# A change to a kernel

A Trainium2 kernel in Tile. Each change is traced through the code before it is run; then its result is given, and at the end why.

## The inputs

From the reference program:

~~~python
D_MODEL = 1024
BATCH = 1
SEQ = 256
DEPTH = 1
MLA_HEADS = 8
MLA_Q_LORA = 384
MLA_KV_LORA = 256
MLA_DN = 64
MLA_DR = 32
MLA_DV = 64
ROPE_THETA = 10000.0
Q_BLOCK = 128
SSM_HEADS = 16
SSM_HEAD_DIM = 64
SSM_D_INNER = SSM_HEADS * SSM_HEAD_DIM
SSM_GROUPS = 4
SSM_STATE = 64
SSM_CONV = 5
SSM_CHUNK = 128
SSM_CONV_DIM = SSM_D_INNER + 2 * SSM_GROUPS * SSM_STATE
CNV_CH = 512
CNV_WIDTH = 31
N_EXPERTS = 32
TOP_K = 4
D_FF = 1024
SWIGLU_LIMIT = 7.0
SWIGLU_ALPHA = 1.702
MOE_BLOCK = 128
DN_ALPHA = (2 * DEPTH) ** 0.25
DN_BETA = (8 * DEPTH) ** -0.25
IN_SIZES = (MLA_Q_LORA, MLA_KV_LORA, MLA_DR,
            SSM_D_INNER, SSM_CONV_DIM, 2 * SSM_HEADS,
            CNV_CH, CNV_CH,
            3 * D_MODEL)
N_IN = sum(IN_SIZES)
kernel_name = "hybrid_mla_ssd_conformer_moe_deepnorm"
~~~

The reference program's inputs, by name, type and shape:

~~~text
x: float32 [1, 256, 1024]
w_in: float32 [1, 1024, 7360]
b_in: float32 [1, 7360]
mla_q_norm: float32 [1, 384]
mla_kv_norm: float32 [1, 256]
mla_w_uq: float32 [1, 384, 768]
mla_w_ukv: float32 [1, 256, 1024]
w_br_attn: float32 [1, 512, 1024]
ssm_conv_w: float32 [1, 5, 1536]
ssm_conv_b: float32 [1, 1536]
ssm_dt_bias: float32 [1, 2, 16]
ssm_a_log: float32 [1, 2, 16]
ssm_d: float32 [1, 16]
ssm_norm: float32 [1, 1024]
w_br_ssm: float32 [1, 1024, 1024]
cnv_dw_w: float32 [1, 31, 512]
cnv_dw_b: float32 [1, 512]
cnv_ln_g: float32 [1, 512]
cnv_ln_b: float32 [1, 512]
w_br_conv: float32 [1, 512, 1024]
b_br_conv: float32 [1, 1024]
w_out: float32 [1, 1024, 1024]
ln1_g: float32 [1, 1024]
ln1_b: float32 [1, 1024]
router_w: float32 [1, 1024, 32]
router_b: float32 [1, 32]
moe_w_gate_up: float32 [1, 32, 1024, 2048]
moe_b_gate_up: float32 [1, 32, 2048]
moe_w_down: float32 [1, 32, 1024, 1024]
moe_b_down: float32 [1, 32, 1024]
ln2_g: float32 [1, 1024]
ln2_b: float32 [1, 1024]
~~~

## The kernel

This version passes the check below. Parts that the changes do not touch are left out, as marked.

~~~python
from contextlib import ExitStack
import numpy as np
import concourse.bass as bass
import concourse.tile as tile
from concourse import mybir
from concourse._compat import with_exitstack
F32 = mybir.dt.float32
F32R = mybir.dt.float32r
I32 = mybir.dt.int32
U32 = mybir.dt.uint32
AF = mybir.ActivationFunctionType
ALU = mybir.AluOpType
AX = mybir.AxisListType
PSUM = bass.MemoryType.PSUM
P = 128
D = 1024
S = 256
KT = D // P
# ... lines 19 to 22 left out
NE = 32
FF = 1024
CAP = 64
TINY = 32
TOP = CAP + TINY
# ... lines 28 to 30 left out
RSQRT_SEED = float(0x5F3759DF)
# ... lines 32 to 38 left out
MANUAL = {mybir.EngineType.PE}
# ... lines 40 to 54 left out
def _plan():
    blocks, phase = [], {}
    r = np.arange
    def proj(off):
        cols = off + r(P) if np.isscalar(off) else off
        for kt in range(KT):
# ... lines 61 to 106 left out
VEC = {}
# ... lines 108 to 118 left out
def _consts():
    cols = [[], []]
    n = [0, 0]
    def add(name, a, part=0):
        a = np.asarray(a, np.float32)
        CST[name] = (part, n[part], a.shape[1])
        n[part] += a.shape[1]
# ... lines 126 to 128 left out
    add("ones", np.ones((P, P)))
# ... lines 130 to 140 left out
    add("iota_s", np.broadcast_to(np.arange(1, P + 1), (P, P)))
    e, n_ = np.arange(2 * NE) // 2, np.arange(2 * NE) % 2
    add("sel", (((p[:, None] // NE) % 2) == n_) & (p[:, None] % NE == e))
    slot = np.stack([p % CAP, p % TINY, p % TINY + CAP, p + TOP, p + TOP + P], 1) + 1
    add("slot", slot)
# ... lines 146 to 148 left out
def tile_trunk(ctx, tc, xT_d, xn_d, wf_d, vec_d, row_d, rw_d, cst_d, cst2_d, rope_d, ln1_d, ln2_d,
               bgu_d, bdn_d, wgu_d, wdn_d, out_d):
    nc = tc.nc
    V, A, T, PO = nc.vector, nc.scalar, nc.tensor, nc.gpsimd
# ... lines 153 to 155 left out
    def mm(name, shape=None):
        return psp.tile(shape or [P, 512], F32, tag="mm", name=name, bufs=4)
    def sm(name, shape=None):
        return psp.tile(shape or [P, 512], F32, tag="sm", name=name, bufs=4)
    cst = [p0.tile(list(CONSTS.shape), F32, name="cst"), None]
    def C(name, a=0, b=None):
        i, o, w = CST[name]
        return cst[i][:, o + a:o + (w if b is None else b)]
    def W(name, i):
        o, _ = VEC[name]
# ... lines 166 to 170 left out
    def slot(n, name, shape, dt=F32):
        return rings[n].tile(shape, dt, tag=f"r{n}", name=name, bufs=1)
    def open_ring(name, lo, hi):
        pool = ctx.enter_context(tc.tile_pool(name=name, bufs=1, side="right", reuse_waits="tile"))
        rings.update({n: pool for n in range(lo, hi)})
    open_ring("ring", 0, NR[0])
    wps, frs, xhs, mix, early = [ExitStack() for _ in range(5)]
# ... lines 178 to 181 left out
    m0 = early.enter_context(tc.tile_pool(name="m0", bufs=1, side="right"))
    vec = wp.tile([P, NV], F32, name="vec")
    xraw = slot(0, "xraw", [P, KT, S])
    xh = fx.tile([P, KT, S], F32R, name="xh")
    xl = fx.tile([P, KT, S], F32R, name="xl")
# ... lines 187 to 190 left out
    def unit(u):
        if u not in units:
# ... lines 193 to 197 left out
            for a in range(0, UB, n):
                b = slice(a, a + n)
                A.copy(h[:, b], raw[:, b])
# ... lines 201 to 218 left out
    for q in range(4):
        sl = slice(2 * q, 2 * q + 2)
        nc.sync.dma_start(xraw[:, sl], xT_d[:, sl])
        A.copy(xh[:, sl], xraw[:, sl])
# ... lines 223 to 225 left out
    cst[1] = m1.tile(list(CONSTS2.shape), F32, name="cst2")
# ... lines 227 to 235 left out
    def acc3(ps, nk, mh, ml):
        for k in range(nk):
            wh, wl = nxt()
            T.matmul(ps, wh, mh(k), start=(k == 0), stop=False)
            T.matmul(ps, wh, ml(k), start=False, stop=False)
            T.matmul(ps, wl, mh(k), start=False, stop=(k == nk - 1))
    def rsqrt(r, v, t):
        V.tensor_scalar(r.bitcast(I32), v.bitcast(I32), -0.5, RSQRT_SEED, op0=ALU.mult, op1=ALU.add)
        for _ in range(3):
# ... lines 245 to 247 left out
    def proj(name):
        ps = mm(name, [P, S])
        acc3(ps, KT, lambda k: xh[:, k], lambda k: xl[:, k])
        return ps
    def split(dst_h, dst_l, src):
        A.copy(dst_h, src)
        last["dve"] = V.tensor_sub(dst_l, src, dst_h.bitcast(F32))
    nh = sum(VEC["clb"])
# ... lines 256 to 262 left out
    def tmp(name, shape=None, tag="t1", bufs=4, dt=F32, pool=None):
        return (pool or m1).tile(shape or [P, S], dt, tag=tag, name=name, bufs=bufs)
    ups, cpr = slot(5, "ups", [P, 4 * (S + 30) + 2 * S]), None
# ... lines 266 to 268 left out
    cbc = slot(6, "cbc", [P, 8, S])
# ... lines 270 to 274 left out
    xs = slot(7, "xs", [P, 8, S])
    sz = slot(8, "sz", [P, 8, S])
    vkt = slot(4, "vkt", [P, 6 * S])
    vt = vkt[:, 0:4 * S].rearrange("p (c n) -> p c n", c=2)
    krr, tab = vkt[:, 4 * S:5 * S], vkt[:, 5 * S:6 * S]
    qts = slot(2, "qts", [P, 4, 2, S])
    kts = slot(3, "kts", [P, 4, 2, S])
# ... lines 282 to 290 left out
    def colsum(name, t):
        ps = sm(name, [P, 2])
        for c in range(2):
            T.matmul(ps[:, c:c + 1], t[:, c * P:(c + 1) * P], C("ones", 0, 1), start=True, stop=True)
        return ps
    def fold(name, src):
        t = tmp(name)
        V.tensor_reduce(t, src.rearrange("p c n -> p n c"), axis=AX.X, op=ALU.add)
        return t
    def spread(name, col):
        ps = sm(name, [P, S])
        for c in range(2):
            T.matmul(ps[:, c * P:(c + 1) * P], col[:, c:c + 1].to_broadcast([P, P]), C("ident"),
                     start=True, stop=True)
        return ps
    def rstd(name, ps, n, eps):
        w = m1.tile([P, 3, 2], F32, tag="rst", name=name + "w", bufs=4)
        V.tensor_scalar(w[:, 0], ps, 1.0 / n, eps, op0=ALU.mult, op1=ALU.add)
        rsqrt(w[:, 1], w[:, 0], w[:, 2])
        return w[:, 1]
    def do_cnv(c):
        pa = proj(f"pa{c}")
        at = tmp(f"cav{c}")
        A.activation(at, pa, AF.Identity, bias=W("b_a", c), scale=1.0)
        yield
        pg = proj(f"pg{c}")
        th = tmp(f"cth{c}")
        A.activation(th, pg, AF.Tanh, bias=W("b_g", c), scale=0.5)
# ... lines 319 to 338 left out
        V.scalar_tensor_tensor(dst, th, 1.0, acc, op0=ALU.add, op1=ALU.mult)
    def do_dt(_):
        sc = m0
        pdt = sm("pdt", [P, 2, NE])
        for c in range(2):
            T.transpose(pdt[:, c], dts[0][64:96, c * P:(c + 1) * P], C("ident")[64:96, 64:96])
        dtb = row[:, 0:NE]
        dtr = sc.tile([P, 2, NE], F32, name="dtr")
        V.tensor_tensor(dtr, pdt, dtb.unsqueeze(1).to_broadcast([P, 2, NE]), op=ALU.add)
        ee = sc.tile([P, 2, NE], F32, name="ee")
        A.activation(ee, dtr, AF.Abs)
        A.activation(ee, ee, AF.Exp, scale=-1.0)
        sv = sc.tile([P, 2, NE], F32, name="sv")
# ... lines 352 to 354 left out
        zz = sc.tile([P, 2, NE], F32, name="zz")
        V.tensor_mul(zz, sv, sv)
        qq = sc.tile([P, 2, NE], F32, name="qq")
# ... lines 358 to 360 left out
        V.scalar_tensor_tensor(qq, qq, 1.0, sv, op0=ALU.add, op1=ALU.mult)
        V.tensor_scalar(dtr, dtr, 0.0, 0.5, op0=ALU.max, op1=ALU.mult)
        V.tensor_add(dtv, dtr, qq)
        V.tensor_scalar_mul(dtv, dtv, 2.0)
        na = sc.tile([P, NE], F32, name="na")
# ... lines 366 to 368 left out
        A.copy(selr, C("addm", 0, NE))
        yield
        r2s = []
        for c in range(2):
            pr = sm(f"pr{c}", [P, 2, 16])
            for dr in range(2):
                m = (("slf", "uf"), ("ub", "slb"))[dr][c]
                T.matmul(pr[:, dr], C(m), av[:, c, dr * 16:dr * 16 + 16], start=True, stop=True)
# ... lines 377 to 379 left out
            r2 = sc.tile([P, 2, NE], F32, name=f"r2{c}")
# ... lines 381 to 383 left out
        for c, r2 in enumerate(r2s):
            prt = sm(f"prT{c}", [64, P])
            T.transpose(prt, r2.rearrange("p a e -> p (a e)"), C("ident"))
            cs = slice(c * P, (c + 1) * P)
            A.copy(csT[:, cs], prt)
# ... lines 389 to 392 left out
    def do_kr(_):
# ... lines 394 to 399 left out
        pkk = sm("pkk", [P, S])
        T.matmul(pkk, C("addm")[0:64], kro[0:64], start=True, stop=True)
        A.copy(krr, pkk)
    def do_cqn(_):
        parts = ((0, 3, "qn"), (3, 2, "kvn"))
        sqs = slot(1, "csq", [P, 5, S])
        A.activation(sqs, cq, AF.Square)
        sums = [fold(f"c{lo}f", sqs[:, lo:lo + n]) for lo, n, _ in parts]
        yield
        ws = [rstd(f"c{lo}", colsum(f"c{lo}s", t), n * P, 1e-6) for (lo, n, _), t in zip(parts, sums)]
        yield
        rs = [spread(f"c{lo}r", w) for (lo, _, _), w in zip(parts, ws)]
        for (lo, n, gn), r in zip(parts, rs):
            for t in range(n):
                V.scalar_tensor_tensor(cq[:, lo + t], cq[:, lo + t], W(gn, t), r, op0=ALU.mult, op1=ALU.mult)
                split(cqh[:, lo + t], cql[:, lo + t], cq[:, lo + t])
    def do_z(t):
        pz = proj(f"pz{t}")
        th = tmp(f"zth{t}")
        A.activation(th, pz, AF.Tanh, bias=W("b_z", t), scale=0.5)
        zv = tmp(f"zv{t}")
        A.activation(zv, pz, AF.Identity, bias=W("b_z", t), scale=0.5)
        V.scalar_tensor_tensor(sz[:, t], th, 1.0, zv, op0=ALU.add, op1=ALU.mult)
    def do_v(_):
        pv = [mm(f"pv{c}") for c in range(2)]
# ... lines 425 to 432 left out
        for c in range(2):
            A.copy(vt[:, c], pv[c])
    def do_qk(j):
        for i in range(2):
            pq = mm(f"pq{j}{i}", [P, S])
            acc3(pq, 3, lambda k: cqh[:, k], lambda k: cql[:, k])
            n_, r_ = (slice(0, 64), slice(64, 128)) if i == 0 else (slice(64, 128), slice(0, 64))
            A.copy(qts[n_, j, i], pq[n_])
            V.tensor_mul(qts[r_, j, i], pq[r_], tab[r_])
            A.copy(kts[r_, j, i], krr[r_])
        pkn = mm(f"pkn{j}", [P, S])
        acc3(pkn, 2, lambda k: cqh[:, 3 + k], lambda k: cql[:, 3 + k])
        A.copy(kts[0:64, j, 0], pkn[0:64])
        A.copy(kts[64:128, j, 1], pkn[64:128])
    def do_att(j):
        qt, kt_ = qts[:, j], kts[:, j]
        if j == 0:
            att["pe"] = slot(0, "pe", [P, 4, 2, S])
            att["pt"] = slot(1, "pt", [P, 2, 2, 2, S])
        pes = []
        pscs = [mm(f"psc{j}{qb}", [P, 2, S]) for qb in range(2)]
# ... lines 454 to 471 left out
        for qb, pe in enumerate(pes):
            ptp = mm(f"ptp{j}{qb}", [P, 2, 2, P])
            for i in range(2):
                for kb in range(2):
                    T.transpose(ptp[:, i, kb], pe[:, i, kb * P:(kb + 1) * P], C("ident"))
            A.copy(pt_[:, :, :, qb * P:(qb + 1) * P], ptp)
        yield
        po = mm(f"po{j}", [P, S])
# ... lines 480 to 485 left out
    def do_mid(_):
        early.close()
        m2s.append(mix.enter_context(tc.tile_pool(name="m2", bufs=1, side="right", reuse_waits="tile")))
    def do_ssd(g):
        m2 = m2s[0]
        cb = tmp(f"cb{g}", [P, 6, P], tag="cb", bufs=1, pool=m2)
        gp_ = slice((g % 2) * 64, (g % 2) * 64 + 64)
        for s in range(2):
            pcb = sm(f"pcb{g}{s}", [P, S])
            T.matmul(pcb, bmat[gp_, g // 2, s * P:(s + 1) * P], cmat[gp_, g // 2], start=True, stop=True)
            dg = pcb[:, s * P:(s + 1) * P]
            V.tensor_mul(cb[:, s], dg, C("uf"))
            V.tensor_mul(cb[:, 2 + s], dg, C("ub"))
            A.copy(cb[:, 4 + s], pcb[:, (1 - s) * P:(2 - s) * P])
        xd = tmp(f"xd{g}", [P, 2, 2, 256], tag="xd", bufs=1, pool=m2)
        for c in range(2):
            ptx = sm(f"ptx{g}{c}", [P, 256])
            for i in range(2):
                T.transpose(ptx[:, i * P:(i + 1) * P], xs[:, 2 * g + i, c * P:(c + 1) * P], C("ident"))
# ... lines 505 to 510 left out
        for dr in range(2):
            yield
            src_c, far = dr, 1 - dr
            fs = slice(far * P, (far + 1) * P)
# ... lines 515 to 517 left out
            for hh in range(2):
                pb = sm(f"pcs{g}{dr}{hh}", [P, 2, S])
# ... lines 520 to 537 left out
        py = sm(f"py{g}", [P, 2, S])
        for pr_ in range(2):
            for n_, (dr, full) in enumerate(((0, True), (1, True), (0, False), (1, False))):
# ... lines 541 to 568 left out
    def do_conf(_):
# ... lines 570 to 576 left out
        V.tensor_tensor(cacc, cacc, rm.unsqueeze(1).to_broadcast([P, 4, S]), op=ALU.subtract)
# ... lines 578 to 584 left out
        V.tensor_tensor(cacc, cacc, r.unsqueeze(1).to_broadcast([P, 4, S]), op=ALU.mult)
# ... lines 586 to 592 left out
    def do_g(d):
        for key in ("gc", "ga", "gs"):
            pg = proj(f"pg_{key}{d}")
            th = fr.tile([P, S], F32, tag="gth", name=f"th_{key}{d}", bufs=3 * NAHEAD)
            A.activation(th, pg, AF.Tanh, bias=W("b_" + key, d), scale=0.5)
# ... lines 598 to 601 left out
    def do_br(d):
        yc = gths["gc", d]
        pc = sm(f"ybc{d}", [P, S])
        acc3(pc, 4, lambda k: cvh[:, k], lambda k: cvl[:, k])
        V.scalar_tensor_tensor(yc, pc, W("bbc", d), yc, op0=ALU.add, op1=ALU.mult)
        for key, hh, ll, n in (("ga", oth, otl, 4), ("gs", ssh, ssl, 8)):
            yield
            th = gths[key, d]
            pb = sm(f"yb_{key}{d}", [P, S])
# ... lines 611 to 623 left out
    def ring_tile(name, n=None):
# ... lines 625 to 627 left out
        return slot(SLOTS[n % NR[4]], f"ew{n}_{name}", [P, 2048])
    def do_pre(n):
        e, u = divmod(n, 12)
        assert n == nload[0]
        t = ring_tile(f"{e}_{u}")
# ... lines 633 to 638 left out
    def load(e, u, n=None):
        if (e, u) in pre:
            return pre.pop((e, u))
        t = ring_tile(f"{e}_{u}", n)
# ... lines 643 to 651 left out
    live = {}
# ... lines 653 to 658 left out
    with tc.manual_schedule(engines=MANUAL):
# ... lines 660 to 662 left out
    lnp = ctx.enter_context(tc.tile_pool(name="lnp", bufs=1, side="right"))
    rw = lnp.tile([P, KT, NE], F32, name="rw")
    bgu_t = lnp.tile([P, 1024], F32R, name="bgu_t")
    bdn_t = lnp.tile([P, 512], F32R, name="bdn_t")
    rcs = lnp.tile([P, 2, NE], F32, name="rcs")
    lnr = lnp.tile([16, P], F32, name="lnr")
    lgb = lnp.tile([P, 2, KT], F32, name="lgb")
    V.tensor_copy(lgb.rearrange("p i k -> p (i k)"), vec[:, VEC["lng"][0]:VEC["lng"][0] + 2 * KT])
# ... lines 671 to 680 left out
    def biases():
        for t_, d_, n in ((bgu_t, bgu_d, 1024), (bdn_t, bdn_d, 512)):
            b_ = wp.tile([P, UB, P], F32, tag="raw", name=f"bst{n}", bufs=3).rearrange("p b n -> p (b n)")[:, 0:n]
            nc.sync.dma_start(b_, d_)
            A.copy(t_, b_)
            V.tensor_sub(t_[64:128], b_[64:128], t_[64:128].bitcast(F32))
    def router_weights():
        w2 = fr.tile([P, S], F32, tag="gth", name="rwb", bufs=3 * NAHEAD).rearrange("p (k e) -> p k e", k=KT)
        V.tensor_tensor(w2, rw, lgb[:, 1].unsqueeze(2).to_broadcast([P, KT, NE]), op=ALU.mult)
        V.tensor_reduce(rcs[:, 1], w2.rearrange("p k e -> p e k"), axis=AX.X, op=ALU.add)
        V.tensor_tensor(rw, rw, lgb[:, 0].unsqueeze(2).to_broadcast([P, KT, NE]), op=ALU.mult)
        V.tensor_reduce(rcs[:, 0], rw.rearrange("p k e -> p e k"), axis=AX.X, op=ALU.add)
        ps = sm("prcs", [P, 2, NE])
        T.matmul(ps, C("ones"), rcs, start=True, stop=True)
        V.tensor_copy(rcs, ps)
# ... lines 696 to 698 left out
    with tc.manual_schedule(engines=MANUAL):
        for n_, (kind, i) in enumerate(ORDER[N_MIX + 1:], N_MIX + 1):
            advance(kind, i)
            if kind == "g" and all(k != "g" for k, _ in ORDER[n_ + 1:]):
# ... lines 703 to 713 left out
    pw = [[sm(f"pw{c}{n}") for n in range(2)] for c in range(2)]
    held = []
    def out(group, c, ns):
        for kk, wh, wl in group:
            for i, (st, mv) in enumerate(((mxh, wh), (mxh, wl), (mxl, wh))):
# ... lines 719 to 721 left out
    with tc.manual_schedule(engines=MANUAL):
# ... lines 723 to 727 left out
                        last["sp"] = nc.sync.dma_start(xn[:, c], xn_d[c * P:(c + 1) * P])
                    A.mul(xn[:, c], xn[:, c], DN_ALPHA)
            if k < 5:
                for c in range(2):
                    out(held, c, (0, 1))
                held = []
    def ln_steps(mv, st):
        r, v, t = mv[:, 3:4], mv[:, 1:2], mv[:, 2:3]
        steps = [lambda: V.bn_aggr(mv[:, 0:2], st), lambda: V.tensor_scalar_add(v, v, 1e-5),
                 lambda: V.tensor_scalar(r.bitcast(I32), v.bitcast(I32), -0.5, RSQRT_SEED,
                                         op0=ALU.mult, op1=ALU.add)]
        for _ in range(3):
            steps += [lambda: V.tensor_mul(t, r, v),
                      lambda: V.scalar_tensor_tensor(t, t, -0.5, r, op0=ALU.mult, op1=ALU.mult),
                      lambda: V.scalar_tensor_tensor(r, t, 1.5, r, op0=ALU.add, op1=ALU.mult)]
        return steps
    def zip_run(*lists):
        for i in range(max(map(len, lists))):
            for l in lists:
                if i < len(l):
                    l[i]()
    while extra:
        with tc.issue_after(last["sp"].ins):
            last["sp"] = extra.pop(0)()
    wps.close()
    open_ring("ring4", NR[3], NR[4])
    do_pre(NR[3])
    while extra:
        extra.pop(0)()
    mo = ctx.enter_context(tc.tile_pool(name="mo", bufs=1, reuse_waits="tile"))
    nh_, nl_ = [t.rearrange("p (c n) -> p c n", c=2) for t in hi_lo("n")]
    acc = xn
    x1t = [mo.tile([P, KT, P], F32, tag="xg", name=f"x1t{c}", bufs=2) for c in range(2)]
    raw = mo.tile([P, D], F32, name="rawx")
    xgx = raw.rearrange("p (k n) -> p k n", k=KT)
    blt = mo.tile([P, NE, 2], F32R, name="blt")
    Gm = [mo.tile([P, NE], F32, name=f"Gm{c}") for c in range(2)]
# ... lines 765 to 770 stand in the diff
    ch = chain.enter_context(tc.tile_pool(name="ch", bufs=1, reuse_waits="tile"))
    pl, prk = [None, None], [None, None]
    Pm = [ch.tile([P, NE], F32, name=f"Pm{c}") for c in range(2)]
    eq = [ch.tile([P, 4, NE], F32, name=f"eq{c}") for c in range(2)]
    v8 = [ch.tile([P, 8], F32, name=f"v8{c}") for c in range(2)]
    nrm = ch.tile([P, 2, D], F32, name="nrm")
    def residual(c, n):
        ns = slice(n * 512, (n + 1) * 512)
        V.scalar_tensor_tensor(xn[:, c, ns], pw[c][n], 0.5, xn[:, c, ns], op0=ALU.mult, op1=ALU.add)
    def bns(c, n):
        V.bn_stats(lnv[c][1][:, n], xn[:, c, n * 512:(n + 1) * 512])
    def ln_row(i):
        pb = bank(i, f"lnr{i}", [P, 4, P])
        for k in range(4):
            r = i * 4 + k
            T.matmul(pb[:, k], C("ident")[0:16, r:r + 1].to_broadcast([16, P]), lnr, start=True, stop=True)
        return pb.rearrange("p a b -> p (a b)")
    def turn(c):
        for hf in range(2):
            ptp = mm(f"x1tp{c}{hf}", [P, 4, P])
            for k in range(4):
                kk = hf * 4 + k
                T.transpose(ptp[:, k], xn[:, c, kk * P:(kk + 1) * P], C("ident"))
            A.copy(x1t[c][:, hf * 4:hf * 4 + 4], ptp)
    def raw_logits(c, ks=range(KT)):
        if pl[c] is None:
            pl[c] = sm(f"plg{c}", [P, NE])
        for k in ks:
            T.matmul(pl[c], x1t[c][:, k], rw[:, k], start=(k == 0), stop=(k == KT - 1))
    def norm(c):
        mv = lnv[c][0]
        V.scalar_tensor_tensor(mv[:, 4:5], mv[:, 0:1], -1.0, mv[:, 3:4], op0=ALU.mult, op1=ALU.mult)
        for dst in (nh_, nrm):
            A.activation(dst[:, c], xn[:, c], AF.Identity, bias=mv[:, 4:5], scale=mv[:, 3:4])
    def low(c, n, eng):
        h = slice(n * 512, (n + 1) * 512)
        eng.tensor_tensor(nl_[:, c, h], nrm[:, c, h], nh_[:, c, h].bitcast(F32), op=ALU.subtract)
    def choose(c):
# ... lines 809 to 812 left out
        return [
# ... lines 814 to 818 left out
            lambda: V.tensor_tensor(eq[c], C("iota_e").unsqueeze(1).to_broadcast([P, 4, NE]),
                                    f8[:, 0:4].unsqueeze(2).to_broadcast([P, 4, NE]), op=ALU.is_equal),
            lambda: V.tensor_reduce(Pm[c], eq[c].rearrange("p k e -> p e k"), axis=AX.X, op=ALU.add)]
    def ranks(c):
        if c == 0:
            prk[0] = sm("prk0", [P, NE])
        T.matmul(prk[c], C("uf"), Pm[c], start=(c == 0), stop=True)
        if c == 0:
            prk[1] = sm("prk1", [P, NE])
            T.matmul(prk[1], C("ones"), Pm[0], start=True, stop=False)
# ... lines 829 to 836 left out
        V.tensor_tensor(gq, eq[c], ge.unsqueeze(2).to_broadcast([P, 4, NE]), op=ALU.mult)
        V.tensor_reduce(Gm[c], gq.rearrange("p k e -> p e k"), axis=AX.X, op=ALU.add)
    def onehot(dst, c, e0):
        V.tensor_tensor(dst[:, c], C("iota_s", 0, CAP).unsqueeze(1).to_broadcast([P, 2, CAP]),
                        rank[c][:, e0:e0 + 2].unsqueeze(2).to_broadcast([P, 2, CAP]), op=ALU.is_equal)
    def gather(pg, c, oh, parts=(0, 1)):
        for i in parts:
            src = (nh_, nl_)[i]
            for hf in range(2):
                T.matmul(pg[hf], oh, src[:, c, hf * 512:(hf + 1) * 512],
                         start=(c == 0 and i == 0), stop=(c == 1 and i == 1))
    def xcopy(dst, src, k):
        if k % 2:
            V.tensor_scalar(dst, src, lgb[:, 0, k:k + 1], lgb[:, 1, k:k + 1], op0=ALU.mult, op1=ALU.add)
        else:
            A.activation(dst, src, AF.Identity, scale=lgb[:, 0, k:k + 1], bias=lgb[:, 1, k:k + 1])
    def spread_rows(dst, src, name):
        for hf in range(2):
            pT = sm(f"pgt{name}{hf}", [P, 4, P])
            for k in range(4):
                T.transpose(pT[:, k], src(4 * hf + k), C("ident"))
            for k in range(4):
                xcopy(dst[:, 4 * hf + k], pT[:, k], 4 * hf + k)
    def rowk(k):
        return raw[:, k * P:(k + 1) * P]
    def pair(oh, c):
        return oh[:, c].rearrange("p r s -> p (r s)")
    def bias_lhs(e):
        bl = mo.tile([P, 2, CAP], F32R, tag="bl", name=f"bl{e}", bufs=2)
        V.tensor_copy(bl, blt[:, e].bitcast(F32).unsqueeze(2).to_broadcast([P, 2, CAP]))
        return bl.rearrange("p a b -> p (a b)")
    PO.memset(rankT.bitcast(F32), 0.0)
    with tc.manual_schedule():
        def part(c, n):
            out(held, c, (n,))
        def stats(c, n):
            residual(c, n)
            bns(c, n)
        l0, l1 = [ln_steps(*lnv[c]) for c in range(2)]
        out(held[:2], 0, (0, 1))
        for n in range(2):
            out(held[2:], 0, (n,))
            stats(0, n)
        part(1, 0)
        zip_run(l0, [lambda: None] * 2 + [lambda: residual(1, 0), lambda: None, lambda: None, lambda: bns(1, 0)])
        turn(0)
        part(1, 1)
        raw_logits(0, range(0, 4))
        stats(1, 1)
        turn(1)
        norm(0)
        raw_logits(0, range(4, KT))
        zip_run(l1, [lambda: None] * 5 + choose(0))
        norm(1)
        for n in range(2):
            low(0, n, PO)
        low(1, 0, PO)
        raw_logits(1)
        xg0 = mo.tile([P, KT, P], F32, tag="xg", name="xg0", bufs=2)
        lnt = ch.tile([P, 2, D], F32, name="lnt")
        for i in range(2):
            nc.sync.dma_start(lnt[:, i], ln1_d[i].partition_broadcast(P))
        ranks(0)
        zip_run(choose(1), [lambda: None, lambda: V.tensor_mul(rank[0], Pm[0], prk[0]),
                            lambda: onehot(ohp[0], 0, 0)])
        pg = [mm(f"pgx0{hf}") for hf in range(2)]
        gather(pg, 0, pair(ohp[0], 0), (0,))
        ranks(1)
        gather(pg, 0, pair(ohp[0], 0), (1,))
        V.tensor_mul(rank[1], Pm[1], prk[1])
# ... lines 907 to 912 stand in the diff
        gather(pg, 1, pair(ohp[0], 1))
        A.copy(raw[:, 0:512], pg[0])
        V.tensor_copy(raw[:, 512:D], pg[1])
        A.copy(blt.rearrange("p e n -> p (e n)"), C("sel"))
        bl0 = bias_lhs(0)
        spread_rows(xg0, rowk, "0")
        prt = sm("prt", [NE, 2, P])
        for c in range(2):
            T.transpose(prt[:, c], rank[c], C("ident"))
        A.mul(lnt, lnt, DN_ALPHA)
        gates(0)
        gates(1)
        last["ch"] = V.tensor_copy(cmx[96:P], cmx[96:P])
        A.copy(rankT[0:NE], prt.rearrange("e c t -> e (c t)"))
        A.copy(idr, C("ident"))
        for c in range(2):
            PO.tensor_tensor(acc[:, c], nrm[:, c], lnt[:, 0], op=ALU.mult)
            PO.tensor_tensor(acc[:, c], acc[:, c], lnt[:, 1], op=ALU.add)
    chain.close()
    ex = ctx.enter_context(tc.tile_pool(name="ex", bufs=1, reuse_waits="tile"))
    psums.close()
    pse = ctx.enter_context(tc.tile_pool(name="pse", bufs=1, space=PSUM))
# ... lines 935 to 941 stand in the diff
        gv = ex.tile([P, 256], F32, tag="gv", name=f"gv{name}", bufs=2)
        V.tensor_scalar_min(gv, ps[:, 0:256], LIMIT)
        sg = ex.tile([P, 256], F32, tag="sg", name=f"sg{name}", bufs=2)
        A.activation(sg, gv, AF.Tanh, scale=0.5 * SIG_ALPHA)
        uv = ex.tile([P, 256], F32, tag="uv", name=f"uv{name}", bufs=2)
        V.tensor_scalar(uv, ps[:, 256:512], LIMIT, -LIMIT, op0=ALU.min, op1=ALU.max)
        V.scalar_tensor_tensor(gv, sg, 1.0, gv, op0=ALU.add, op1=ALU.mult)
        V.scalar_tensor_tensor(uv, uv, 1.0, gv, op0=ALU.add, op1=ALU.mult)
        return uv
    def turned(uv, name, pT=None):
        if pT is None:
            pT = sm(f"pT{name}", [P, 2, P])
        for j in range(2):
            T.transpose(pT[:, j], uv[:, j * P:(j + 1) * P], C("ident"))
        hT = ex.tile([P, 2, P], F32, tag="hT", name=f"hT{name}", bufs=4)
        A.activation(hT, pT, AF.Copy, scale=0.5)
        return hT
    def gate_slots(lhs, e, name):
        pgs = sm(f"pgs{name}", [P, 1])
        for c in range(2):
            l = lhs(c).bitcast(F32)
            n = l.shape[-1]
            for h in range(P // n):
                T.matmul(pgs[h * n:(h + 1) * n], l, Gm[c][:, e:e + 1], start=(c == 0), stop=(c == 1))
        gsl = ex.tile([P, 1], F32, tag="gsl", name=f"gsl{name}", bufs=2)
        V.tensor_copy(gsl, pgs)
        return gsl
# ... lines 969 to 975 stand in the diff
    def scatter(pos, c, sc, ys, start=True):
        for i, y in enumerate(ys):
            for n in range(2):
                r = slice(n * 64, (n + 1) * 64)
                T.matmul(pos[n], sc[r, c * P:(c + 1) * P], y[r], start=(start and i == 0), stop=(i == 1))
    def add(c, n, po):
        dst = acc[:, c, n * 512:(n + 1) * 512]
        V.tensor_add(dst, dst, po)
    def flush(prev):
        if prev:
            e, sc, yh, yl = prev
            for c in range(2):
                pos = [sm(f"pos{e}{c}{n}") for n in range(2)]
# ... lines 989 to 1079 stand in the diff
            V.tensor_scalar(oh[:, c], C("iota_s"), rank[c][:, e:e + 1], -float(TOP + part * P),
                            op0=ALU.subtract, op1=ALU.is_equal)
        return oh
    def heavy_gather(e, part, ohx):
        nm = f"{e}h{part}"
        pg = [sm(f"pgx{nm}{hf}") for hf in range(2)]
        for c in range(2):
            gather(pg, c, ohx[:, c])
        rows = []
        for i in range(4):
            r = ex.tile([P, 256], F32, tag=("gv", "uv")[i % 2], name=f"raw{nm}{i}", bufs=2)
            (V.tensor_copy if i % 2 else A.copy)(r, pg[i // 2][:, i % 2 * 256:(i % 2 + 1) * 256])
            rows.append(r)
        spread_rows(xgx, lambda k: rows[k // 2][:, k % 2 * P:(k % 2 + 1) * P], nm)
    def heavy(e, part, wt, cur):
        nm = f"{e}h{part}"
        ohx = heavy_onehot(e, part)
        heavy_gather(e, part, ohx)
        bls = [blt[:, e, n:n + 1].to_broadcast([P, P]) for n in range(2)]
        qs = [(h, q) for q in range(2) for h in range(2)]
        ps = {hq: bank(i, f"pGU{nm}{hq[0]}{hq[1]}") for i, hq in enumerate(qs)}
        for h, q in qs:
            T.matmul(ps[h, q], bls[h], bgu_t[:, q * 512:(q + 1) * 512], start=True, stop=False)
        for k in range(KT):
            for h, q in qs:
                T.matmul(ps[h, q].rearrange("p (g n) -> p g n", g=2), xgx[:, k], quarter(wt[k], h, q),
                         start=False, stop=(k == KT - 1))
        gsl = gate_slots(lambda c: ohx[:, c], e, nm)
        _, sc, yh, yl = cur
        scatter_lhs(e, 3 + part, sc, nm)
        hT = {hq: turned(swiglu(ps[hq], f"{nm}_{hq[0]}{hq[1]}"), f"{nm}_{hq[0]}{hq[1]}") for hq in qs}
        for n in range(2):
            pY = bank(n, f"pY{nm}{n}")
            T.matmul(pY, bls[n], bdn_t, start=True, stop=False)
            for b in range(2):
                for h in range(2):
                    for j in range(2):
                        T.matmul(pY, hT[h, b][:, j], wt[KT + 2 * b + h][:, j, n * 512:(n + 1) * 512],
                                 start=False, stop=(b == 1 and h == 1 and j == 1))
            weigh(pY, gsl, yh, yl)
            for c in range(2):
                po = sm(f"pos{nm}{c}{n}")
                for i, y in enumerate((yh, yl)):
                    T.matmul(po, sc[:, c * P:(c + 1) * P], y, start=(i == 0), stop=(i == 1))
                add(c, n, po)
    parked = (ex.tile([P, S], F32R, name="sc"), ex.tile([P, 512], F32R, name="yh"),
              ex.tile([P, 512], F32R, name="yl"))
    ENG = mybir.EngineType
    ALL = (ENG.PE, ENG.Activation, ENG.DVE, ENG.Pool, ENG.SP)
# ... lines 1129 to 1134 stand in the diff
        more = e // 2 + 1 < NE // 2
        if e % 2 == 0:
            oh, xg = ohn, xgn
            if more:
                ohn = mo.tile([P, 2, 2, CAP], F32R, tag="ohp", name=f"ohp{e + 2}", bufs=2)
                xgn = mo.tile([P, KT, P], F32, tag="xg", name=f"xg{e + 2}", bufs=2)
                with tc.issue_after(last["ch"].ins):
                    for c in range(2):
                        onehot(ohn, c, e + 2)
        def fill(arm, e=e, more=more):
            if more and e % 2 == 0:
                pg = [sm(f"pgx{e}{arm}{hf}") for hf in range(2)]
                for c in range(2):
                    gather(pg, c, pair(ohn, c))
                A.copy(raw[:, 0:512], pg[0])
                V.tensor_copy(raw[:, 512:D], pg[1])
            elif more:
                spread_rows(xgn, rowk, f"{e}{arm}")
        wt = [load(e, u) for u in range(12)]
        bl = nbl
        if e + 1 < NE:
            nbl = bias_lhs(e + 1)
        if e == NE - 1:
            flush(prev)
            prev = None
            free = [nload[0] + i for i in range(4)]
            with tc.If(count(NE, ALL) > TOP):
                for x in range(NE):
                    with tc.If(count(x, ALL) > TOP):
# ... lines 1164 to 1179 stand in the diff
        st2 = ex.tile([P, 2, 2, 6], F32, name="st2")
        _, sc, yh, yl = prev
        pz = [[None, None], [None, None]]
        def total(c):
            for n in range(2):
                pz[c][n] = sm(f"pz{c}{n}")
                if c == 0:
                    T.matmul(pz[c][n], C("ident"), acc[:, c, n * 512:(n + 1) * 512], start=True, stop=False)
            scatter(pz[c], c, sc, (yh, yl), start=(c == 1))
        def add1(n):
            dst = acc[:, 1, n * 512:(n + 1) * 512]
            V.tensor_add(dst, dst, pz[1][n])
            pz[1][n] = dst
        def bns2(c, n):
            V.bn_stats(st2[:, c, n], pz[c][n])
        def finish(c):
            yo, mv = acc[:, c], mv2[:, c]
            mean, rs = mv[:, 0:1], mv[:, 3:4]
            lo, hi = slice(0, 512), slice(512, D)
            def scaled(n, q):
                A.activation(yo[:, q], pz[c][n], AF.Identity, bias=mv[:, 4:5], scale=rs)
                V.tensor_tensor(yo[:, q], yo[:, q], lg[n], op=ALU.mult)
            def low1():
                if c:
                    V.scalar_tensor_tensor(yo[:, lo], yo[:, lo], mean, lg[0], op0=ALU.subtract, op1=ALU.mult)
                else:
                    scaled(0, lo)
            def high():
                scaled(1, hi)
                for i in range(2):
                    q = slice(512 + i * 256, 768 + i * 256)
                    PO.tensor_tensor(yo[:, q], yo[:, q], lb[i], op=ALU.add)
            def low2():
                if c:
                    V.scalar_tensor_tensor(yo[:, lo], yo[:, lo], rs, lg[2], op0=ALU.mult, op1=ALU.add)
                else:
                    V.tensor_tensor(yo[:, lo], yo[:, lo], lg[2], op=ALU.add)
            def store():
                for q in (lo, hi):
                    nc.sync.dma_start(out_d[c * P:(c + 1) * P, q], yo[:, q])
            return low1, high, low2, store
        total(0)
        total(1)
        lg = [ln_row(i) for i in range(4)]
        lb = [ex.tile([P, 256], F32, tag="hT", name=f"lb{i}", bufs=4) for i in range(2)]
        for i in range(2):
            A.copy(lb[i], lg[3][:, i * 256:(i + 1) * 256])
# ... lines 1227 to 1243 left out
def pack(inputs):
    f = {k: np.asarray(v) for k, v in inputs.items()}
    x = f["x"][0]
    src = {k: f[k][0] for k in ("w_in", "mla_w_uq", "mla_w_ukv", "w_br_attn", "w_br_ssm", "w_br_conv", "w_out")}
    wf = np.zeros((NU * UB, P, P), np.float32)
    for i, (name, k0, cols) in enumerate(BLOCKS):
        wf[i] = src[name][k0:k0 + P][:, cols]
# ... lines 1251 to 1281 left out
    kp = lambda a: a.reshape(KT, P, -1).transpose(1, 0, 2)
# ... lines 1283 to 1292 left out
def kernel(**inputs):
# ... lines 1294 to 1298 left out
    for name in _INS:
        a = packed[name]
        arrays[f"in_{name}_dram"] = a
        args.append(nc.dram_tensor(f"in_{name}_dram", a.shape, mybir.dt.from_np(a.dtype), kind="ExternalInput").ap())
# ... lines 1303 to 1307 left out
~~~

## The check

Each version is built for the chip and then run in the instruction-level simulator with its race detector on. The run must end, and the outputs must be finite and agree with the reference within bounds. A version can fail by a data race, a semaphore race, a deadlock, NaN or inf, wrong values, a read of memory that it has not written, or a refusal by the build. The simulator fills memory that was never written with NaN and refuses most reads of bytes that still belong to an earlier tile. Tile gives a tile its slot at its first write; tiles of one tag take their slots in the order in which the code first writes them, while other ready work may be reordered; a deadlock over slots is found when the kernel is built. The race detector takes semaphore waits and drains, with what follows from them, as order. Queue order serves between TensorE's matmuls and transposes, except in the row-tile case below; on another engine it does not order a compute instruction's write after an earlier compute instruction's read, whatever the distance. It also counts as data races, when nothing orders them, two engines on one PSUM bank and 32-partition quadrant, reads included; two matmuls from different row tiles of one tiling mode into one bank and quadrant; and two Pool instructions in which different Q7 cores both read or both write the same 16 partitions, the cores being counted from each operand's start partition. A wait on an engine's compute instruction covers its earlier compute instructions. Most reads of SBUF or PSUM bytes last written under another tensor's name are refused, padding included.

## Change 1, to the kernel above

~~~diff
--- before.py
+++ after.py
@@ -765,6 +765,8 @@
     rank = [mo.tile([P, NE], F32, name=f"rank{c}") for c in range(2)]
     rankT = mo.tile([P, S], F32R, name="rankT")
     cnt = mo.tile([P, NE + 1], I32, name="cnt")
+    flag = mo.tile([P, 3, NE], I32, name="flag")
+    base = mo.tile([P, NE], F32, name="base")
     idr = mo.tile([P, P], F32R, name="idr")
     ohp = [mo.tile([P, 2, 2, CAP], F32R, tag="ohp", name=f"ohp{t}", bufs=2) for t in range(1)]
     chain = ExitStack()
@@ -907,6 +909,13 @@
         onehot(ohp[0], 1, 0)
         low(1, 1, V)
         V.tensor_copy(cnt[96:P, 0:NE], prk[1][96:P])
+        pn = mm("pn", [P, NE])
+        for c in range(2):
+            T.matmul(pn, C("ones"), Pm[c], start=(c == 0), stop=(c == 1))
+        V.tensor_scalar(base, pn, float(CAP), float(CAP), op0=ALU.is_gt, op1=ALU.mult)
+        V.tensor_scalar(flag[:, 0], pn, float(TINY), None, op0=ALU.is_gt)
+        V.tensor_scalar(flag[:, 1], pn, float(CAP), None, op0=ALU.is_gt)
+        V.scalar_tensor_tensor(flag[:, 2], pn, float(TINY), flag[:, 1], op0=ALU.is_le, op1=ALU.add)
         cmx = ch.tile([P, 1], F32, name="cmx")
         V.tensor_reduce(cmx[96:P], prk[1][96:P], axis=AX.X, op=ALU.max)
         V.tensor_copy(cnt[96:P, NE:NE + 1], cmx[96:P])
@@ -935,7 +944,7 @@
     def bank(i, name, shape=None):
         return pse.tile(shape or [P, 512], F32, tag=f"g{i}", name=name, bufs=1)
     def sm(name, shape=None):
-        return pse.tile(shape or [P, 512], F32, tag="sm", name=name, bufs=4)
+        return pse.tile(shape or [P, 512], F32, tag="sm", name=name, bufs=3)
     def quarter(w, h, q):
         return w.rearrange("p (g n) -> p g n", g=2)[:, :, h * 512 + q * 256:h * 512 + (q + 1) * 256]
     def swiglu(ps, name):
@@ -969,7 +978,10 @@
     def scatter_lhs(e, slot_, sc, name):
         pbr = sm(f"pbr{name}", [P, S])
         T.matmul(pbr, idr[:, e:e + 1].to_broadcast([P, P]), rankT, start=True, stop=True)
-        V.tensor_scalar(sc, pbr, C("slot", slot_, slot_ + 1), None, op0=ALU.is_equal)
+        if slot_ == 1:
+            V.tensor_scalar(sc, pbr, base[:, e:e + 1], C("slot", 1, 2), op0=ALU.subtract, op1=ALU.is_equal)
+        else:
+            V.tensor_scalar(sc, pbr, C("slot", slot_, slot_ + 1), None, op0=ALU.is_equal)
     def weigh(pY, gsl, yh, yl):
         A.activation(yh, pY, AF.Copy, scale=gsl)
         V.scalar_tensor_tensor(yl, pY, gsl, yh.bitcast(F32), op0=ALU.mult, op1=ALU.subtract)
@@ -989,91 +1001,111 @@
                 scatter(pos, c, sc, (yh, yl))
                 for n in range(2):
                     add(c, n, pos[n])
-    def light(e, oh, xg, bl, wt, prev, cur, fill):
-        s_ = slice((e % 2) * CAP, (e % 2 + 1) * CAP)
-        ps = [bank(2 + q, f"pGU{e}{q}") for q in range(2)]
-        for q in range(2):
-            T.matmul(ps[q], bl, bgu_t[:, q * 512:(q + 1) * 512], start=True, stop=False)
+    def grp(t, g):
+        return t[g * TINY:(g + 1) * TINY]
+    def expert(e, oh, xg, bl, wt, prev, cur, fill):
+        many, over, four = flags(e, ALL3)
+        many_pe, four_pe = many, four
+        lo = (e % 2) * CAP
+        s_ = slice(lo, lo + CAP)
         _, sc, yh, yl = cur
-        for k in range(KT):
-            for q in range(2):
-                for h in range(2):
-                    T.matmul(ps[q][h * 64:(h + 1) * 64].rearrange("p (g n) -> p g n", g=2), xg[:, k, s_],
-                             quarter(wt[k], h, q), start=False, stop=(k == KT - 1))
-            if k == 1:
-                fill("l") if e % 2 else flush(prev)
-            if k == 5:
-                gsl = gate_slots(lambda c: oh[:, c, e % 2], e, f"{e}")
-        pY = bank(0, f"pY{e}")
-        T.matmul(pY, bl, bdn_t, start=True, stop=False)
-        uv = [swiglu(ps[q], f"{e}_{q}") for q in range(2)]
-        flush(prev) if e % 2 else fill("l")
-        scatter_lhs(e, 0, sc, f"{e}")
-        pT = bank(1, f"pT{e}", [P, 2, 2, P])
-        hT = [turned(uv[q], f"{e}_{q}", pT[:, q]) for q in range(2)]
+        fills = lambda: fill("")
+        first, second = (fills, lambda: flush(prev)) if e % 2 else (lambda: flush(prev), fills)
+        ohs = ex.tile([P, 2, TINY], F32R, tag="ohs", name=f"ohs{e}", bufs=2)
+        for c in range(2):
+            V.tensor_scalar(ohs[:, c], C("iota_s", 0, TINY), base[:, e:e + 1], rank[c][:, e:e + 1],
+                            op0=ALU.add, op1=ALU.is_equal)
+        xs_ = ex.tile([P, KT, TINY], F32, tag="xsm", name=f"xsm{e}", bufs=2)
+        A.copy(xs_, xg[:, :, lo:lo + TINY])
+        with tc.If(over):
+            with pe_order():
+                pg = sm(f"pgs{e}m", [P, KT, TINY])
+                for k in range(KT):
+                    for c in range(2):
+                        for i, src in enumerate((nh_, nl_)):
+                            T.matmul(pg[:, k], src[:, c, k * P:(k + 1) * P], ohs[:, c],
+                                     start=(c == 0 and i == 0), stop=(c == 1 and i == 1))
+                for k in range(KT):
+                    xcopy(xs_[:, k], pg[:, k], k)
+        pL = [bank(2 + q, f"pGL{e}{q}") for q in range(2)]
+        pS = bank(4, f"pGS{e}")
+        for k0 in range(0, KT, 2):
+            with tc.If(many_pe):
+                with pe_order():
+                    if k0 == 0:
+                        for q in range(2):
+                            T.matmul(pL[q], bl, bgu_t[:, q * 512:(q + 1) * 512], start=True, stop=False)
+                    for k in (k0, k0 + 1):
+                        for q in range(2):
+                            for h in range(2):
+                                T.matmul(pL[q][h * 64:(h + 1) * 64].rearrange("p (g n) -> p g n", g=2),
+                                         xg[:, k, s_], quarter(wt[k], h, q), start=False, stop=(k == KT - 1))
+            with tc.If(four_pe):
+                with pe_order():
+                    if k0 == 0:
+                        for g, (h, q) in enumerate(QUARTERS):
+                            T.matmul(grp(pS, g), bl[:, g * TINY:(g + 1) * TINY].bitcast(F32),
+                                     bgu_t[:, q * 512:(q + 1) * 512].bitcast(F32), start=True, stop=False)
+                    for k in (k0, k0 + 1):
+                        for g, (h, q) in enumerate(QUARTERS):
+                            T.matmul(grp(pS, g).rearrange("p (g n) -> p g n", g=2), xs_[:, k],
+                                     quarter(wt[k], h, q), start=False, stop=(k == KT - 1))
+            if k0 == 0:
+                with pe_order():
+                    first()
+        with tc.If(many):
+            uv = [swiglu(pL[q], f"{e}_{q}") for q in range(2)]
+        with tc.If(four):
+            uc = swiglu(pS, f"{e}s")
+        with pe_order():
+            second()
+        pYL, pYS = bank(0, f"pYL{e}"), bank(1, f"pYS{e}")
+        with tc.If(many):
+            with pe_order():
+                gL = gate_slots(lambda c: oh[:, c, e % 2], e, f"{e}")
+                scatter_lhs(e, 0, sc, f"{e}")
+                T.matmul(pYL, bl, bdn_t, start=True, stop=False)
+                pT = sm(f"pT{e}", [P, 2, 2, P])
+                hL = [turned(uv[q], f"{e}_{q}", pT[:, q]) for q in range(2)]
+        with tc.If(four):
+            with pe_order():
+                gS = gate_slots(lambda c: ohs[:, c], e, f"{e}s")
+                for n in range(2):
+                    T.matmul(grp(pYS, 2 * n), bl[:, n * CAP:n * CAP + TINY].bitcast(F32), bdn_t.bitcast(F32),
+                             start=True, stop=False)
+                hS = turned(uc, f"{e}s")
         for b in range(2):
-            for h in range(2):
-                for j in range(2):
-                    lhs = hT[b][:, j, h * CAP:(h + 1) * CAP]
-                    for n in range(2):
-                        T.matmul(pY[n * 64:(n + 1) * 64], lhs, wt[KT + 2 * b + h][:, j, n * 512:(n + 1) * 512],
-                                 start=False, stop=(b == 1 and h == 1 and j == 1))
-        weigh(pY, gsl, yh, yl)
-    def tiny(nm, e, oh, xg, bl, wt, cur, slot_, first, second):
-        ps = bank(2, f"pGU{nm}")
-        quarters = [(h, q) for h in range(2) for q in range(2)]
-        _, sc, yh, yl = cur
-        def grp(t, g):
-            return t[g * TINY:(g + 1) * TINY]
-        for g, (h, q) in enumerate(quarters):
-            T.matmul(grp(ps, g), bl[:, g * TINY:(g + 1) * TINY].bitcast(F32),
-                     bgu_t[:, q * 512:(q + 1) * 512].bitcast(F32), start=True, stop=False)
-        for k in range(KT):
-            for g, (h, q) in enumerate(quarters):
-                T.matmul(grp(ps, g).rearrange("p (g n) -> p g n", g=2), xg[:, k],
-                         quarter(wt[k], h, q), start=False, stop=(k == KT - 1))
-            if k == 1:
-                first()
-            if k == 5:
-                gsl = gate_slots(oh, e, nm)
-        pY = bank(0, f"pY{nm}")
-        for n in range(2):
-            T.matmul(grp(pY, 2 * n), bl[:, n * CAP:n * CAP + TINY].bitcast(F32), bdn_t.bitcast(F32),
-                     start=True, stop=False)
-        uv = swiglu(ps, nm)
-        second()
-        scatter_lhs(e, slot_, sc, nm)
-        hT = turned(uv, nm, bank(1, f"pT{nm}", [P, 2, P]))
-        for b in range(2):
-            for h in range(2):
-                g = 2 * h + b
-                for j in range(2):
-                    for n in range(2):
-                        T.matmul(grp(pY, 2 * n + j), hT[:, j, g * TINY:(g + 1) * TINY],
-                                 wt[KT + 2 * b + h][:, j, n * 512:(n + 1) * 512],
-                                 start=(j == 1 and (b, h) == (0, 0)), stop=((b, h) == (1, 1)))
-        weigh(pY, gsl, yh, yl)
-    def small(e, oh, xg, bl, wt, prev, cur, fill):
-        lo = (e % 2) * CAP
-        both = (lambda: fill("t"), lambda: flush(prev))
-        tiny(f"{e}t", e, lambda c: oh[:, c, e % 2, 0:TINY], xg[:, :, lo:lo + TINY], bl, wt, cur, 1,
-             *(both if e % 2 else both[::-1]))
-    def extra_chunk(e, bl, wt, cur):
-        nm = f"{e}m"
-        oh = ex.tile([P, 2, TINY], F32R, tag="ohm", name=f"oh{nm}", bufs=1)
-        for c in range(2):
-            V.tensor_scalar(oh[:, c], C("iota_s", 0, TINY), rank[c][:, e:e + 1], -float(CAP),
-                            op0=ALU.subtract, op1=ALU.is_equal)
-        pg = sm(f"pg{nm}", [P, KT, TINY])
-        for k in range(KT):
-            for c in range(2):
-                for i, src in enumerate((nh_, nl_)):
-                    T.matmul(pg[:, k], src[:, c, k * P:(k + 1) * P], oh[:, c],
-                             start=(c == 0 and i == 0), stop=(c == 1 and i == 1))
-        xg = ex.tile([P, KT, TINY], F32, tag="xge", name=f"xg{nm}", bufs=1)
-        for k in range(KT):
-            xcopy(xg[:, k], pg[:, k], k)
-        tiny(nm, e, lambda c: oh[:, c], xg, bl, wt, cur, 2, lambda: flush(cur), lambda: None)
+            with tc.If(many_pe):
+                with pe_order():
+                    for h in range(2):
+                        for j in range(2):
+                            for n in range(2):
+                                T.matmul(pYL[n * 64:(n + 1) * 64], hL[b][:, j, h * CAP:(h + 1) * CAP],
+                                         wt[KT + 2 * b + h][:, j, n * 512:(n + 1) * 512],
+                                         start=False, stop=(b == 1 and h == 1 and j == 1))
+            with tc.If(four_pe):
+                with pe_order():
+                    for h in range(2):
+                        down_quarter(pYS, hS, wt[KT + 2 * b + h], b, h)
+        with tc.If(many):
+            weigh(pYL, gL, yh, yl)
+        with tc.If(over):
+            with pe_order():
+                flush(cur)
+        with tc.If(four):
+            with pe_order():
+                scatter_lhs(e, 1, sc, f"{e}s")
+                weigh(pYS, gS, yh, yl)
+    QUARTERS = [(h, q) for h in range(2) for q in range(2)]
+    def down_quarter(pY, hT, w, b, h):
+        g = 2 * h + b
+        for j in range(2):
+            for n in range(2):
+                T.matmul(grp(pY, 2 * n + j), hT[:, j, g * TINY:(g + 1) * TINY],
+                         w[:, j, n * 512:(n + 1) * 512],
+                         start=(j == 1 and (b, h) == (0, 0)), stop=((b, h) == (1, 1)))
+    def pe_order():
+        return tc.manual_schedule(engines={mybir.EngineType.PE})
     def heavy_onehot(e, part):
         oh = ex.tile([P, 2, P], F32R, tag="sg", name=f"ohx{e}h{part}", bufs=2)
         for c in range(2):
@@ -1129,6 +1161,11 @@
     def count(e, engines):
         return nc.values_load(cnt[P - 1:P, e:e + 1], engines=engines, min_val=0, max_val=S,
                               skip_runtime_bounds_check_because="a count of the 256 tokens")
+    ALL3 = (ENG.PE, ENG.Activation, ENG.DVE)
+    def flags(e, engines):
+        return [nc.values_load(flag[0:1, i, e:e + 1], engines=engines, min_val=0, max_val=1,
+                               skip_runtime_bounds_check_because="a comparison or a sum of two that exclude each other")
+                for i in range(3)]
     ohn, xgn, nbl = ohp[0], xg0, bl0
     prev = None
     for e in range(NE):
@@ -1164,16 +1201,7 @@
                         for part in range(2):
                             heavy(x, part, [load(x, u, free[u % 4]) for u in range(12)], (f"{x}x", *parked))
         cur = (e, *parked)
-        rv = count(e, (ENG.PE, ENG.Activation, ENG.DVE))
-        with tc.If(rv <= TINY) as few:
-            with tc.manual_schedule(engines={mybir.EngineType.PE}):
-                small(e, oh, xg, bl, wt, prev, cur, fill)
-        with few.Else():
-            with tc.manual_schedule(engines={mybir.EngineType.PE}):
-                light(e, oh, xg, bl, wt, prev, cur, fill)
-            with tc.If(rv > CAP):
-                with tc.manual_schedule(engines={mybir.EngineType.PE}):
-                    extra_chunk(e, bl, wt, cur)
+        expert(e, oh, xg, bl, wt, prev, cur, fill)
         prev = cur
     with tc.manual_schedule():
         mv2 = ex.tile([P, 2, 5], F32, name="mv2")
~~~

### Trace

1. The diff, hunk by hunk.
 - Hunk 1: `flag` [P, 3, NE] I32 and `base` [P, NE] F32 join pool `mo`, 384 + 128 bytes per partition.
 - Hunk 2: `pn`, an `mm` PSUM tile, two matmuls into it, and four Vector instructions writing `base` and `flag`.
 - Hunk 3: `sm` in pool `pse` goes from `bufs=4` to `bufs=3`.
 - Hunk 4: `scatter_lhs` with slot 1 subtracts `base[:, e:e + 1]`.
 - Hunk 5: `light`, `tiny`, `small` and `extra_chunk` become `expert`, a series of `tc.If` blocks; new tags `ohs`, `xsm` and bank tag `g4`; `ohm` and `xge` go.
 - Hunk 6: `flags` loads three registers per expert.
 - Hunk 7: the If/Else becomes one call of `expert`.

2. Hunk 1, space. `mo` gains 512 bytes. `ex` loses 256 + 1024 and gains 2·256 + 2·1024, net 1280. Growth is under 2 KiB and the total cannot be formed from the printed lines, so no sum is made.

3. Hunk 2, values. `T.matmul(pn, C("ones"), Pm[c], ...)` sums the 0/1 entries of 256 tokens into every partition: exact counts in fp32. Count 20 gives base 0, flags (0, 0, 1). Count 50 gives 0, (1, 0, 0). Count 70 gives 64, (1, 1, 1). `Pm[1]` was written by the `choose(1)` list, run before. Each of the four instructions has only `pn` from PSUM, within the single PSUM tensor input that the Trainium skill's PSUM page allows VectorE; `flag[:, 1]` is an SBUF integer input, which the Vector page says is converted. The `flag[:, 1]` to `flag[:, 2]` read-after-write is between tracked tiles and gets a wait from the framework. Only Vector reads `pn`'s bank. `pn` is the third of four `mm` tiles after the two `pgx0` ones; its slot's earlier holder is an `x1tp` tile whose `A.copy` is already ahead in the code. This hunk closes.

4. Hunk 4, values. For count 70, ranks 65 to 70 minus 64 give 1 to 6, and `C("slot", 1, 2)` is p % 32 + 1. `ohs` compares iota 1..32 + 64 with rank: the same tokens. For count 20 base is 0 and both reduce to the old small case. Both pointer scalars are F32, as the shared scalar dtype rule requires. This closes.

5. Hunk 3, PSUM total. Tags are g0, g1 (`pYL`, `pYS`), g2, g3 (`pL`), g4 (`pS`) and three `sm`: 5 + 3 = 8 banks. `heavy` and `ln_row` use only g0 to g3. It fits exactly. The question is then whether any code keeps four `sm` tiles alive at once.
 - `flush`: two `pos` at a time, each read by `add` before the next c. Fits.
 - `heavy_gather`: two `pgx`, copied out, then `pgt` tiles. Fits.
 - `expert`: `pgs`, `pbr`, `pT` in one block, each read in that block. Fits.
 - The tail: `total(0)` takes `pz00`, `pz01`; `total(1)` takes `pz10`, `pz11`. That is four, so it is followed in step 6.

6. The tail runs under `with tc.manual_schedule():`, with no engine list, as opposed to the `engines={PE}` form used elsewhere, so every engine's order is taken as the code's order. Slots before `pz11`: three, held by `pz00`, `pz01`, `pz10`. Which can free first?
 - `pz10`: `scatter` loops `for i, y` outside `for n`, so PE issues pz10 (i=0), pz11 (i=0), pz10 (i=1), pz11 (i=1). `pz10` has a PE write after `pz11`'s first write, and its read in `add1(0)` follows that. It cannot free in time.
 - `pz00` and `pz01`: with c = 0, `scaled` reads them by `A.activation(yo[:, q], pz[c][n], ...)`. No call of `finish` is printed before `lg = [ln_row(i) ...]` and `A.copy(lb[i], lg[3]...)`; the calls fall in left-out lines after it. So on ACT the `lb` copies stand before `scaled`. They need `ln_row(3)`, PE matmuls that stand after `total(1)`, and therefore after `pz11`'s first write.
 The cycle: `pz11` first write, waits for `pz00`'s release, waits for ACT `scaled`, behind ACT `lb` copy, waits for `ln_row(3)` on PE, behind `pz11`. With `bufs=4` the fourth slot broke it; with 3 nothing does. The flags play no part, so the input does not matter.

7. Hunk 5, Vector tags. `swiglu` returns a tile of tag `uv`, `bufs=2`. In expert 0, `uv = [swiglu(pL[q], ...) for q in range(2)]` fills both slots. Next `uc = swiglu(pS, f"{e}s")` asks for a third `uv` tile. Has either been released? Both are last read by `turned(uv[q], ...)` in the later `with tc.If(many)`, after `second()`. The old code never held more than two: `light` had two, `tiny` one. Tiles are allotted at build time whether a branch is taken or not, so `uc`'s first write waits on a transpose further down the code. Only moving the whole later `If(many)` block ahead of `If(four)` would free a slot. Conditional blocks are scheduled as discrete units, and the printed lines do not settle whether one may overtake another. So this is a very probable second cycle, and one met earlier in the code than step 6.

8. Remaining tags. `gv` and `sg`: each is last read inside its own `swiglu`, so reuse is fine. `hT`: `hL` two plus `hS` one, of four. `gsl`: `gL` and `gS`, two of two, with the previous expert's read by its own `weigh`. `ohs` and `xsm` rotate over two with all readers in the same expert. All close.

9. First writes under conditions. `xs_` is written unconditionally by `A.copy`, then overwritten under `over`; `yh`, `yl` and `sc` are written by whichever of `many` and `four` holds, and at least one always holds; for count 70, `flush(cur)` consumes the large part before the four-group part rewrites them. `pL` and `pS` are each opened and read under matching flags. No unwritten read shows. `pS` uses four column groups of 32 rows, one row range each, as `tiny` did; the groups sit in different quadrants of one bank, which the Trainium skill's PSUM page describes as independent.

10. Weighing. Arithmetic, operands, PSUM total and the new flags close. Two slot cycles remain: the third `uv` tile while two wait for later transposes, and the fourth `sm` tile in the fully ordered tail. The second holds on every schedule the code's order permits; the first comes earlier. Both are waits for a slot whose release depends on later work, found when the kernel is built. The forecast is a deadlock.

Verdict before the run: it deadlocks (chance of passing: 4 in 100).

### Result

The version deadlocked.

~~~text
DeadlockException: Deadlock detected!
Tile pz11_30132 (needed by I-30134, InstMatmult from kernel.py::992) is waiting for a slot of tag 'sm' of pool 'pse' (bufs=3); all of that tag's slots are held by pz00_30123, pz01_30125, pz10_30131.
If the tiles on a line above must be live at the same time, raise bufs= for their tag or give some of them another tag.
  line 1332, in kernel: with tile.TileContext(nc) as tc:
~~~

## Trying a fix

Step 6 found it: `pz11` is the fourth live `sm` tile, and the message's holders `pz00`, `pz01`, `pz10` fill `bufs=3` of hunk 3. Eight banks rule out a fourth buffer, so `pz11` needs another tag; `g4`, idle after the last expert's `pS`, supplies the bank.

~~~diff
--- before.py
+++ after.py
@@ -1211,5 +1211,5 @@
         def total(c):
             for n in range(2):
-                pz[c][n] = sm(f"pz{c}{n}")
+                pz[c][n] = bank(4, f"pz{c}{n}") if c and n else sm(f"pz{c}{n}")
                 if c == 0:
                     T.matmul(pz[c][n], C("ident"), acc[:, c, n * 512:(n + 1) * 512], start=True, stop=False)
~~~

Three totals fill the three `sm` slots and `pz11` takes `g4`, whose last holder `pGS31` is read before the tail; `ln_row` keeps to g0 to g3. PSUM stays at eight banks and SBUF is unchanged. Scheduling reached the tail, so the third `uv` tile apparently found a slot. What remains is a race or wrong value in the conditional blocks, which the build stop hid; passing is more likely than not. Chance of passing: 70 in 100.

The patched version passed the check.

The pass confirms the cause, and the finished build shows that the third `uv` tile finds a slot; the patched version was not run on a chip. The patch cures the fault for the check and keeps hunk 3's three `sm` banks. It gives up only that `pz11` now waits for the readers of the last `pS` in `g4`. Moving one of the other three totals to `g4` would also leave three `sm` tiles.

## Why change 1 failed

The deciding rule comes from the message: while every slot of a tag is held, a further tile of that tag must wait for a release, and here each release lies behind the waiting tile's own first write. In the kernel before the change the fourth `sm` slot took that tile. What holds `pz00` and `pz01` rests on calls that are not printed, so that part is likely, not shown.

On a chip. The build stops while the instructions are being ordered, so no program exists and nothing reaches a chip.

The trace in hindsight. Step 6 decided it: it names the tile and the three holders that the message prints. Its part on why `pz00` and `pz01` stay held rested on the unprinted calls of `finish`.

Step 7 is false where it calls the third `uv` tile "a very probable second cycle": the message reports only `pz11`, and the patched version keeps `uc = swiglu(pS, f"{e}s")` and `bufs=2`, yet builds and passes. How the third `uv` tile gets its slot is not shown. Step 10 repeats the error with "Two slot cycles remain"; there is one.

The pass also bears out, in the simulator and for the branches that the drawn inputs take, what steps 3, 4, 8 and 9 closed, and shows that the growth for which step 2 made no sum fits.

To carry over. When a change lowers `bufs` of a tag, count the tiles of that tag live together at every user, the kernel's tail included. Where they outnumber the slots, ask whether the last use of some holder can come before the next tile's first write, in the order that each engine must keep.
